# A change to a kernel

A Trainium2 kernel in raw Bass. Each change is traced through the code before it is run; then its result is given, and at the end why.

## The inputs

From the reference program:

~~~python
D_MODEL = 1024
BATCH = 1
SEQ = 256
DEPTH = 1
HEAD_DIM = 64
MIX_WIDTH = D_MODEL
ATTN_HEADS = 6
ATTN_KV_HEADS = 2
ATTN_GROUP = ATTN_HEADS // ATTN_KV_HEADS
ATTN_WIDTH = ATTN_HEADS * HEAD_DIM
ATTN_KV_WIDTH = ATTN_KV_HEADS * HEAD_DIM
WINDOW = 128
BLOCK_Q = 128
N_BUCKETS = 32
MAX_EXACT = N_BUCKETS // 2
MAX_DISTANCE = WINDOW
RWKV_HEADS = 6
RWKV_HEAD_DIM = 64
RWKV_WIDTH = RWKV_HEADS * RWKV_HEAD_DIM
D_DECAY_LORA = 32
D_AAA_LORA = 32
D_MV_LORA = 16
D_GATE_LORA = 64
RWKV_SHIFT_COLS = 3 * RWKV_WIDTH + D_DECAY_LORA + D_AAA_LORA + D_GATE_LORA
MEM_TOKENS = 256
MEM_HEADS = 4
MEM_WIDTH = MIX_WIDTH - ATTN_WIDTH - RWKV_WIDTH
IN_BASE = ATTN_WIDTH + 2 * ATTN_KV_WIDTH + RWKV_SHIFT_COLS + MEM_WIDTH
D_FF = 2816
CONV_WIDTH = 3
EPS = 1e-6
GN_EPS = 64e-5
L2_EPS = 1e-12
MOBA_HEADS = 8
MOBA_HEAD_DIM = 64
MOBA_BLOCK = 256
MOBA_TOPK = 3
MOBA_Q_CHUNK = 64
DIFF_HEADS = 4
DIFF_HEAD_DIM = 64
ATTN_Q_BLOCK = 128
ROPE_THETA = 10000.0
N_GROUPS = 4
EXPERT_TOPK = 2
def setup_inputs(seed=0):
    out = dict(first_inputs(seed))
    for name, value in second_inputs(seed + 1).items():
        if name != "x":
            out[name + "_2"] = value
    return out
def setup_inputs(seed=0):
    import zlib
    import numpy as np
    out = dict(_drawn_inputs(seed))
    spreads = {}
    factors = {'attn_q_norm': 3.748,
     'attn_k_norm': 3.945,
     'attn_sinks': 8.0,
     'rwkv_w2': 2.744,
     'rwkv_k_k': 3.917,
     'rwkv_ln_b': 7.286,
     'mem_norm_g': 5.857,
     'mem_q_norm': 8.0,
     'mem_k_norm': 8.0,
     'conv_b': 3.394,
     'b_ada_2': 3.362,
     'norm1_g_2': 8.0,
     'lambda_q1_2': 8.0,
     'lambda_k1_2': 8.0,
     'lambda_q2_2': 3.106,
     'lambda_k2_2': 7.409,
     'diff_subln_g_2': 8.0,
     'norm2_g_2': 7.447,
     'b_group_2': 8.0,
     'b_expert_2': 22.271,
     'final_g_2': 8.266}
    for name, (base, spread) in spreads.items():
        noise = np.random.default_rng([zlib.crc32(name.encode()), seed]).standard_normal(out[name].shape)
        drawn = base * np.exp(spread * noise) if base else spread * noise
        out[name] = jnp.asarray(drawn.astype(out[name].dtype))
    for name, factor in factors.items():
        out[name] = (out[name] * factor).astype(out[name].dtype)
    return out
~~~

## The kernel

This version passes the check below. Parts that the changes do not touch are left out, as marked.

~~~python
import math
import numpy as np
import concourse.bass as bass
from concourse import mybir
T = 256
D = 1024
NEG = -1.0e30
LAM0 = 0.8 - 0.6 * math.exp(-0.3 * 0)
NSLOT = 32
NE = 32
def const_layout():
    names = [("ident", 128), ("ones", 128), ("cos", 256), ("sin", 256),
# ... lines 13 to 15 left out
    at, off = {}, 0
    for n, w in names:
        at[n] = (off, w)
# ... lines 19 to 21 left out
    at, width = const_layout()
# ... lines 23 to 74 left out
SEMS = ["par", "par1", "par2", "x_io", "mem", "cst", "cst2", "bias", "gb", "rt", "done", "go0", "go1", "go2",
        *[f"ring{i}" for i in range(10)],
        "pc", "par_v", "nsc", "nve", "npe", "nhi", "nlo", "ht1", "ft2", "fs_v", "fs_a",
        "rp", "rp_sb", "shift", "qp", "qk_sb", "sv_sb", "bias_mm", "bias_v", "band", "lam",
        "hs_mm", "hs_v", "hs_r", "rq_mm", "rq", "qn_mm", "qn", "cp", "ada_k", "ada_d", "ada_w", "ada_sum", "ada", "md",
# ... lines 80 to 88 stand in the diff
                                                "dn", "os", "cb", "y")], "first", "f_a", "f_v"]
class Count:
# ... lines 91 to 97 left out
        self.eng, self.seen = eng, {}
    def wait_ge(self, sem, value):
        if self.seen.get(id(sem), 0) < value:
            self.eng.wait_ge(sem, value)
            self.seen[id(sem)] = value
def block_kernel(nc, A, out):
    from contextlib import ExitStack
    F = mybir.dt.float32
    R = mybir.dt.float32r
# ... lines 107 to 110 left out
    MUL, ADD, SUB, MAX, MIN, EQ = ALU.mult, ALU.add, ALU.subtract, ALU.max, ALU.min, ALU.is_equal
    CL, CW = const_layout()
    CA, CT = CL["bo"][0], CL["turn"][0]
    BASE = 16512
    ctx = ExitStack()
    with ctx:
        s = {n: ctx.enter_context(nc.semaphore("s_" + n)) for n in SEMS}
        def sb(name, off, n, dt=F):
            if off + n > 53208:
                raise ValueError(name)
            return nc.alloc_sbuf_tensor_at(name, [128, n], dt, offset=BASE + 4 * off)[:, :]
        def v(ap, n):
            return ap.rearrange("p (n t) -> p n t", n=n)
        def bc(ap, shape):
            return ap.to_broadcast(shape)
        psum_all = ctx.enter_context(nc.psum_tensor("ps", [128, 4096], F))[:, :]
        psum = [psum_all[:, 512 * i:512 * i + 512] for i in range(8)]
        scratch = nc.dram_tensor("bias_scratch", [6, 384], F, kind="Internal")
        RB, P1 = 12288, 31904
# ... lines 130 to 154 left out
        cat = sb("cat", 41264, 2048)
# ... lines 156 to 162 left out
        Zf = sb("zf", 50848, 1536)
# ... lines 164 to 174 left out
        slotr = [sb(f"wr{i}", 4096 * i, 4096, R) for i in range(3)]
# ... lines 176 to 189 left out
        MK = sb("mk", RB, 3072)
        Mrb = sb("mrb", RB + 3072, 1536)
        MBd = sb("mbd", RB + 4608, 768)
        Moff = sb("moff", RB + 5376, 768)
        XZ = sb("xz", RB + 6144, 1536)
        T1 = sb("t1", RB + 7680, 768)
        rhs_b = sb("rhs", RB + 8448, 384)
        sa_b = sb("sa", RB + 8832, 384)
        ysq = sb("ysq", RB + 9216, 384)
        acc67 = sb("acc67", 51376, 1024)
# ... lines 200 to 206 stand in the diff
        Ub = [sb(f"ub{i}", 49328 + 1024 * i, 1024) for i in range(2)]
        xn2 = sb("xn2", 47264, 2048)
# ... lines 209 to 211 left out
        rot = [sb("rot0", 42144, 512), sb("rot1", 49312, 512)]
# ... lines 213 to 215 left out
        om = [sb(f"om{z}", 49824 + 1024 * z, 1024, R) for z in range(2)]
# ... lines 217 to 244 left out
        C = {n: cst[:, o:o + w] for n, (o, w) in CL.items() if o < CA}
# ... lines 246 to 295 left out
        def wcols(ap, c0, n, at=0):
# ... lines 297 to 301 left out
        class Chunk:
            def __init__(self, name, parts, slot_no, before, tok):
                self.name, self.parts, self.slot_no, self.before, self.tok = name, parts, slot_no, before, tok
                self.ap = SLOTS[slot_no]
        SLOTS = slot + more
        chunks, held, counts = {}, {}, [0] * 10
        def place(name, slot_no, *parts):
            counts[slot_no] += 16 * len(parts)
# ... lines 310 to 316 stand in the diff
            return ("ada", i), wcols(w_ada, 512 * i, 512)
        for slot_no, (name, part) in [(0, (("in", 0), wcols(w_in[512:1024, :], 1664, 512, 2048))), (1, (("in", 1), wcols(w_in, 1024, 512))),
# ... lines 319 to 322 left out
            place(name, slot_no, part)
# ... lines 324 to 327 left out
        late = [*[(("up", i), (wcols(w_up, 256 * i, 256), wcols(w_up, 2816 + 256 * i, 256, 2048))) for i in range(11)],
                *[(("down", i), (wcols(w_dn[512 * i:min(512 * i + 512, 2816), :], 0, 1024),)) for i in range(6)],
                *[(("in2", i), (wcols(w_in2, 512 * c, 512),)) for i, c in enumerate(ORD2)],
                (("pm", 0), (wcols(A["w_proj_moba_2"][0, :, :], 0, 1024),)), (("pd", 0), (wcols(A["w_proj_diff_2"][0, :, :], 0, 1024),)),
                *[(("out2", i), (wcols(w_o2, 512 * i, 512),)) for i in range(2)]]
        for i, (name, parts) in enumerate(late):
            if i == 11:
                for n in range(8, 12):
# ... lines 336 to 342 stand in the diff
                    (lambda sl: sl, A["w_down_2"][0, e, :, :].rearrange("(p c) n -> p (c n)", c=4))]
        order = [(e_, z) for e_ in range(NE - 2) for z in range(3)] + [(NE - 2, 0), (NE - 2, 1), (NE - 1, 0), (NE - 1, 1), (NE - 2, 2)]
        RUNS = [(40608, 1024), (45032, 1024), (24576 + o_ + 512, 512), (26880, 512), (46384, 384), (24576 + CL["sin"][0], 640)]
        runs = [sb(f"run{i}", o, n) for i, (o, n) in enumerate(RUNS)]
# ... lines 347 to 351 left out
        def run_columns(a, b):
            got, at = [], 0
            for run, (o, n) in zip(runs, RUNS):
                lo, hi = max(a, at), min(b, at + n)
# ... lines 356 to 377 left out
        def half_w(j):
            k = halves[j][1].shape[1]
            n = halves[j][1].shape[2]
            return [sp_r[j % 3][z][:, 0:k * n].rearrange("p (k n) -> p k n", k=k) for z in range(2)]
# ... lines 382 to 395 left out
        free = {b: [] for b in range(8)}
        kv, ka, kp_ = Count(), Count(), Count()
        def take(q, b):
            for w in free[b]:
                q.wait_ge(*w)
            return psum[b]
        def mm(q, o, l, r, start=True, stop=True):
            return q.eng.matmul(o, l, r, start=start, stop=stop, skip_group_check=True)
# ... lines 404 to 406 left out
        def mm3(q, o, l, r, start, stop):
            mm(q, o, l[0], r[0], start, False)
            mm(q, o, l[0], r[1], False, False)
            return mm(q, o, l[1], r[0], False, stop)
        PAR = [(0, 0, 16), (0, 16, n_first), (1, 0, 128), (2, 0, n_par - 256)]
        def par_pe(q, i, b):
            r, _, n = PAR[i]
# ... lines 414 to 478 left out
        def norm_ve(q, n, src, dst, after=(), hs=(0, 1), order=None):
# ... lines 480 to 494 left out
        def feat_pe(q, n, src, freed, hs=(0, 1)):
            for h in hs:
                for k in range(0, 8, 4):
# ... lines 498 to 505 left out
                    t.then_inc(s["npe"], 1)
                    free[b] = [freed(2 * h + k // 4)]
        def feat_ve(q, n, dst, gcol, sem, parts=None, hs=(0, 1)):
            e = q.eng
            for h in hs:
                for k in range(0, 8, 4):
                    i = 2 * h + k // 4
                    o = v(dst, 8)[:, k:k + 4, 128 * h:128 * h + 128]
                    q.wait_ge(s["npe"], 4 * n + i + 1)
                    e.tensor_tensor(o, v(psum[FB[n][i]], 4), bc(gcol[:, k:k + 4].unsqueeze(2), [128, 4, 128]), MUL).then_inc(s[sem], 1)
# ... lines 516 to 522 stand in the diff
                for k in range(0, 8, 4):
                    i = 2 * h + k // 4
                    sl = (slice(None), slice(k, k + 4), slice(128 * h, 128 * h + 128))
                    q.wait_ge(s[sem], per * (i + 1))
                    q.eng.activation(v(parts[0], 8)[sl], v(src, 8)[sl], ACT.Copy).then_inc(s["nhi"], 1)
# ... lines 528 to 532 left out
        def proj_pe(q, o, w, c0, act_v, ks=range(8)):
# ... lines 534 to 537 left out
        W_HI = {9: 0, 4: 1, 5: 3, 6: 2, ("q", 0): 1, ("q", 1): 5, 0: 4, 1: 0}
# ... lines 539 to 544 left out
        def whole(ch, c0, r=False):
            return (slotr if r else slot)[ch.slot_no].rearrange("p (k n) -> p k n", k=8)[:, :, c0:c0 + 128]
        def w_hi_sc(q, w):
            ch, c0 = w_of(w)
            q.wait_ge(*ch.tok)
# ... lines 550 to 557 left out
            q.eng.activation(v(w_hi[W_HI[w]], 8), whole(ch, c0), ACT.Copy).then_inc(s["nhi"], 1)
        def w_lo_ve(q, w):
            ch, c0 = w_of(w)
            q.wait_ge(s["nhi"], HI_AT[w])
            q.eng.tensor_tensor(whole(ch, c0, True), whole(ch, c0), v(w_hi[W_HI[w]], 8).bitcast(F), SUB).then_inc(s["nlo"], 1)
        def piece(a, i):
            return v(a, 8)[:, 4 * (i % 2):4 * (i % 2) + 4, 128 * (i // 2):128 * (i // 2) + 128]
        def h_hi_sc(q):
            for i in range(4):
                q.wait_ge(s["ht1"], i + 1)
                q.eng.activation(piece(hT_hi, i), piece(hT1, i), ACT.Copy).then_inc(s["nhi"], 1)
        def h_lo_ve(q):
            for i in range(4):
                q.wait_ge(s["nhi"], i + 1)
                q.eng.tensor_tensor(piece(hT_lo, i), piece(hT1, i), piece(hT_hi, i).bitcast(F), SUB).then_inc(s["nlo"], 1)
        def split_pe(q, o, w, ks):
            ch, c0 = w_of(w)
            q.wait_ge(s["nlo"], HI_AT[w])
            hi, lo = v(w_hi[W_HI[w]], 8), whole(ch, c0, True)
# ... lines 577 to 624 left out
        QPAIRS = [(0, 1, ("in", 0), 256, 3), (2, 3, ("in", 3), 0, 1), (4, 5, ("in", 3), 256, 2), (6, 7, ("kv", 0), 0, 0)]
# ... lines 626 to 628 left out
        def qpair_pe(q, n):
            i, _, name, c0, b = QPAIRS[n]
# ... lines 631 to 635 left out
            for z in range(4):
                h = z // 2
                o, ks = psum[b][:, 256 * h:256 * h + 256], range(4 * (z % 2), 4 * (z % 2) + 4)
# ... lines 639 to 643 left out
        def qpair_sc(q, n):
            i, _, _, _, b = QPAIRS[n]
# ... lines 646 to 887 left out
        UNITS = [("mem", pr, blk) for pr in range(2) for blk in range(2)] + [("win", pr, blk) for pr in range(3) for blk in range(2)]
        NA = len(UNITS)
        A1_STEPS = 3 * NA + 6
        catv = v(cat, 8)
# ... lines 892 to 909 left out
        def attn_pe(q, g):
# ... lines 911 to 921 left out
            if u is not None:
                kind, pr, blk, nk, w, P, st = unit1_of(u)
                if kind == "mem":
                    qt, ks = qkv[:, pr, :], [hrow(qkv[:, 6 + pr, :], h) for h in range(2)]
                else:
                    qt, ks = qkv[:, 2 + pr, :], [hrow(qkv[:, 5, :] if (2 * pr + h) // 3 == h else kb, h) for h in range(2)]
# ... lines 928 to 1013 left out
        RKEYS = [("lo", p, i) for p in range(3) for i in range(3)] + [("kk", i) for i in range(3)]
        RKEYS += [("vt", c) for c in range(2)] + [("bt", z) for z in range(2)] + [("bs", i) for i in range(3)]
        RKEYS += [("g", c, i, z) for c in range(2) for i in range(3) for z in range(2)] + [("d", k) for k in range(4)] + [("off", z) for z in range(2)] + [("rhs0",)]
        for lv in range(1, 6):
            RKEYS += [(k, lv, a) for k in "tu" for a in range(2)]
        RKEYS += [("t6", 0), ("t6", 1), ("u6", 0), ("u6", 1), ("sa", 0), ("st",), ("y", 0), ("rhs1",), ("sa", 1), ("tr", 0), ("y", 1), ("tr", 1)]
        RN = {k: n + 1 for n, k in enumerate(RKEYS)}
# ... lines 1021 to 1040 left out
        XZs = XZ.rearrange("p (s z t) -> p s z t", s=12, z=2)
        T1s, MBs, Mos = v(T1, 12), v(MBd, 12), v(Moff, 12)
        Zfs = v(Zf, 12)
        bsv, ggv = v3(bs), v3(gg)
        su_iu = cst[:, CL["SU"][0]:CL["SU"][0] + 256]
        LO, HI = slice(0, 64), slice(64, 128)
# ... lines 1047 to 1053 left out
        def of_block(ap, c):
            return ap.rearrange("p (z c i) t -> p z c i t", z=2, c=2)[:, :, c, :, :]
# ... lines 1056 to 1149 left out
        def bsum_pe(q):
            q.wait_ge(s["r_bs"], 2)
            for i in range(3):
                b = RB_["bs", i]
                mm(q, take(q, b)[:, 0:256], C["bo"], bsv[:, i, :]).then_inc(s["r_mm"], 1)
                free[b] = [(s["r_bs"], 3 + i)]
        def bonus_ve(q):
            e = q.eng
            for i in range(3):
                q.wait_ge(s["r_mm"], RN["bs", 2])
# ... lines 1160 to 1180 left out
        def vt_ve(q):
            e = q.eng
            for c in range(2):
                b = rbank("vt", c)[:, 0:384].rearrange("p (h k) -> p h k", h=6)
                m = vmu[:, 6 * c:6 * c + 6]
                q.wait_ge(s["r_mm"], RN["vt", c])
# ... lines 1187 to 1190 left out
                e.tensor_tensor(VT[:, 384 * c:384 * c + 384].rearrange("p (h k) -> p h k", h=6), b, bc(m.unsqueeze(2), [128, 6, 64]), ADD).then_inc(s["r_T"], 1)
        def bt_sc(q):
            q.wait_ge(s["band"], 3)
            for z, dst in enumerate((BT, KT_)):
                q.wait_ge(s["r_mm"], RN["bt", z])
                q.eng.activation(dst, rbank("bt", z)[:, 0:384], ACT.Copy).then_inc(s["r_bt"], 1)
        def rwkv_gp(q):
            e = q.eng
            def unit(dst, n):
                return e.tensor_copy(v(dst, n), bc(C["Ic"].unsqueeze(1), [128, n, 64]))
# ... lines 1201 to 1207 left out
            q.wait_ge(s["r_bs"], 8)
            e.memset(Mrb, 0.0).then_inc(s["r_z"], 1)
# ... lines 1210 to 1226 stand in the diff
                for i in range(3):
                    n = 3 * c + i
                    bs_ = [take(q, 4 + 2 * (n % 2) + z) for z in range(2)]
                    for k, cols in ((0, slice(0, 128)), (1, slice(128, 384))):
                        for z in range(2):
                            o = slice(64 * z, 64 * z + 64)
# ... lines 1233 to 1260 left out
            q.wait_ge(s["r_m"], 12)
# ... lines 1262 to 1269 left out
            q.wait_ge(s["r_d"], 12)
            for lv in range(1, 6):
                for a in range(2):
                    take(q, 4 + 2 * a)
                    take(q, 5 + 2 * a)
                    if lv > 1:
                        q.wait_ge(s["r_u"], 2 * lv - 3 + a)
# ... lines 1277 to 1298 left out
            q.wait_ge(s["r_of"], 2)
            for c in range(2):
# ... lines 1301 to 1303 left out
                q.wait_ge(s["r_u"], 10)
# ... lines 1305 to 1310 left out
            for c in range(2):
                b = take(q, 6 + c)
                q.wait_ge(s["r_t"], 11 + c)
# ... lines 1314 to 1335 left out
            def solve(c, b):
                for z, i in PAIRS64:
                    t = mm(q, b[:, 64 * (3 * z + i):64 * (3 * z + i) + 64], Zfs[:, slot_of(c, z, i), :], rhs_b[:, 64 * (3 * z + i):64 * (3 * z + i) + 64])
# ... lines 1339 to 1341 left out
            for n, (z, i) in enumerate(PAIRS64):
                o = 64 * z
                mm(q, st[o:o + 64, 64 * i:64 * i + 64], KT_[:, 128 * i + o:128 * i + o + 64], VTv[:, 0, i, o:o + 64], i == 0, False)
# ... lines 1345 to 1351 stand in the diff
            free[6] = [(s["r_sa"], 1)]
            yield
            q.wait_ge(s["r_u"], 12)
# ... lines 1355 to 1361 left out
            q.wait_ge(s["r_sa"], 1)
# ... lines 1363 to 1372 left out
            q.wait_ge(s["r_st"], 3)
# ... lines 1374 to 1377 left out
            q.wait_ge(s["r_rhs"], 3)
# ... lines 1379 to 1384 left out
            over_state(y1_at, (0,), 1, False).then_inc(s["r_ys"], 1)
            yield
            def turn(c, b):
                take(q, b)
                pace(q, b, 2)
                q.wait_ge(s["r_yv"], 4 * c + 4)
# ... lines 1391 to 1396 left out
            q.wait_ge(s["r_ys"], 1)
            over_state(y1_at, (1,), 1, False)
            q.wait_ge(s["r_sa"], 2)
# ... lines 1400 to 1462 left out
        def rwkv_ve(q):
            e = q.eng
            def spread_of(c):
                ss = yss[:, 12 * c:12 * c + 6]
                q.wait_ge(s["r_ya"], 2 * c + 1)
                e.tensor_reduce(ss, ysq.rearrange("p (h k) -> p h k", h=6), AX.X, ADD).then_inc(s["r_yv"], 1)
                q.wait_ge(s["r_yv"], 4 * c + 1)
                e.tensor_scalar(ss, ss, 1.0 / 64, 64e-5, MUL, ADD).then_inc(s["r_yv"], 1)
                q.wait_ge(s["r_yv"], 4 * c + 2)
                e.reciprocal(ss, ss).then_inc(s["r_yv"], 1)
            def norm(c, b):
                o = b[:, 0:384].rearrange("p (h k) -> p h k", h=6)
                q.wait_ge(s["r_ya"], 2 * c + 2)
                e.tensor_tensor(yn[c].rearrange("p (h k) -> p h k", h=6), o, bc(yss[:, 12 * c + 6:12 * c + 12].unsqueeze(2), [128, 6, 64]), MUL).then_inc(s["r_yv"], 1)
            def gate(c, b):
                q.wait_ge(s["r_mm"], RN["tr", c])
                t = slice(128 * c, 128 * c + 128)
                for i in range(3):
                    e.scalar_tensor_tensor(out=bsv[:, i, t], in0=b[:, 128 * i:128 * i + 128], scalar=col("rwkv_ln_w", i), in1=bsv[:, i, t],
                                           op0=MUL, op1=ADD).then_inc(s["r_n"], 1)
                q.wait_ge(s["r_n"], 4 * c + 3)
                q.wait_ge(s["r_lo"], 12)
                e.tensor_tensor(bsv[:, :, t], bsv[:, :, t], ggv[:, :, t], MUL).then_inc(s["r_n"], 1)
            q.wait_ge(s["r_z"], 6)
            for c in range(2):
                for i in range(3):
                    for z in range(2):
                        sl = slot_of(c, z, i)
                        b = psum[4 + 2 * ((3 * c + i) % 2) + z]
                        q.wait_ge(s["r_mm"], RN["g", c, i, z])
                        e.copy_predicated(MK[:, 256 * sl:256 * sl + 256], i32(su_iu), b[:, 128:384])
                        e.copy_predicated(Mrb[:, 128 * sl:128 * sl + 128], i32(C["IU"]), b[:, 0:128]).then_inc(s["r_m"], 1)
                    yield
            for k in range(4):
                b = psum[4 + k][:, 0:384].rearrange("p (s z t) -> p s z t", s=3, z=2)
                sl = slice(3 * k, 3 * k + 3)
                q.wait_ge(s["r_mm"], RN["d", k])
                q.wait_ge(s["r_z"], 7)
                for dst, mask, z in ((MBs[:, sl, :], C["SUc"], 0), (XZs[:, sl, 1, :], C["L1Tc"], 0), (XZs[:, sl, 0, :], C["LMc"][:, 0:64], 1)):
                    e.copy_predicated(dst, bc(i32(mask).unsqueeze(1), [128, 3, 64]), b[:, :, z, :]).then_inc(s["r_d"], 1)
# ... lines 1503 to 1505 left out
            for lv in range(1, 6):
                lm = bc(i32(C["LMc"][:, 64 * lv:64 * lv + 64]).unsqueeze(1).unsqueeze(1), [128, 2, 3, 64])
# ... lines 1508 to 1514 stand in the diff
                yield
                yield
            for c in range(2):
                q.wait_ge(s["r_mm"], RN["t6", c])
                e.tensor_copy(of_block(T1s[HI, :, :], c), psum[4 + c][HI, 0:384].rearrange("p (z i t) -> p z i t", z=2, i=3)).then_inc(s["r_t"], 1)
# ... lines 1520 to 1525 left out
            q.wait_ge(s["r_mm"], RN["st",])
            q.wait_ge(s["r_E"], 13)
            for i in range(3):
                e.tensor_scalar(st_b[:, 64 * i:64 * i + 64], psum[4][:, 64 * i:64 * i + 64], E1v[:, i, 0, 128:129], eM[:, 2 * i + 1:2 * i + 2],
                                MUL, MUL).then_inc(s["r_st"], 1)
# ... lines 1531 to 1539 left out
            yield
            norm(1, psum[7])
# ... lines 1542 to 1568 stand in the diff
            for n, _ in enumerate(qpair_pe(q, 3)):
                if n == 1:
# ... lines 1571 to 1644 left out
        def half_done(j):
            if j == 32:
                return s["dn_mm"], 4
            if j < 53:
                return s["half_mm"], j + 1 if j < 32 else j
            if j < 57:
                return s["mg_mm"], 2 * (j - 53) + 2
            return s["o2_mm"], (1, 2, 3, 5)[j - 57]
        def ksplit(j):
            k = halves[j][1].shape[1]
            return slice(0, k // 2), slice(k // 2, k)
        def split_sc(q, j, pieces=(0, 1)):
            if j >= len(halves):
# ... lines 1658 to 1664 stand in the diff
        def split_ve(q, j, pieces=(0, 1)):
            if j >= len(halves):
                return
            src, w = halves[j][1], half_w(j)
            for z in pieces:
                ks = ksplit(j)[z]
                q.wait_ge(s["hi"], 2 * j + z + 1)
                q.eng.tensor_tensor(w[1][:, ks, :], src[:, ks, :], w[0][:, ks, :].bitcast(F), SUB).then_inc(s["split"], 1)
        def proj3(q, o, w, c0, act_p, k_n, rdy=lambda k: ()):
            for k in range(k_n):
                for sem, n in rdy(k):
                    q.wait_ge(sem, n)
                t = mm3(q, o, [p[:, k, c0:c0 + 128] for p in w], [a[:, k, :] for a in act_p], k == 0, k == k_n - 1)
            return t
# ... lines 1679 to 1684 left out
        def fshift_ve(q, n, dst, gcol, shift, parts=None, hs=(0, 1), between=None):
            for h in hs:
                for z in range(2):
# ... lines 1688 to 1690 left out
                    if z == 0:
                        q.wait_ge(s["npe"], 4 * n + i + 1)
                        for k in range(4):
                            t = q.eng.tensor_scalar(v(dst, 8)[:, k, 128 * h:128 * h + 128], v(psum[FB[n][i]], 4)[:, k, :],
                                                    gcol[:, k:k + 1], shift[:, k:k + 1], MUL, ADD)
# ... lines 1696 to 1702 stand in the diff
                for z in range(2):
                    i = 2 * h + z
                    o = v(dst, 8)[:, 4 * z:4 * z + 4, 128 * h:128 * h + 128]
                    if z == 1:
                        q.wait_ge(s["npe"], 4 * n + i + 1)
# ... lines 1708 to 1712 left out
                    if parts is not None:
                        q.wait_ge(s["fs_a" if z else "fs_v"], 2 * (n - 3) + h + 1)
                        q.eng.activation(v(parts[0], 8)[:, 4 * z:4 * z + 4, 128 * h:128 * h + 128], o, ACT.Copy).then_inc(s["nhi"], 1)
        hp = [v(p, 8) for p in hb]
# ... lines 1717 to 1719 left out
        def up_pe(q):
            for j in range(22):
# ... lines 1722 to 1728 stand in the diff
            e = q.eng
            for i in range(11):
                U, Uc = v(Uz[i % 2], 4), v(Ub[i % 2], 4)
                for z in range(2):
# ... lines 1733 to 1739 stand in the diff
                    q.wait_ge(s["u_ev"], 2 * i + n // 2 + 1)
                    e.activation(Uc[:, n, :], U[:, n, 2:258], ACT.Identity, scale=col("conv_w", 88 + g), bias=col("conv_b", g)).then_inc(s["u_c"], 1)
                q.wait_ge(s["u_v"], 9 * i + 4)
                e.activation(Uc[:, 0:2, :], Uc[:, 0:2, :], ACT.Silu).then_inc(s["u_s"], 1)
                q.wait_ge(s["u_v"], 9 * i + 9)
                e.activation(ap_[0][:, 2 * i:2 * i + 2, :], Uc[:, 0:2, :], ACT.Copy).then_inc(s["a_hi"], 1)
        def up_ve(q):
            e = q.eng
            for i in range(11):
# ... lines 1749 to 1751 left out
                for n, g in enumerate((2 * i, 2 * i + 1, 22 + 2 * i, 23 + 2 * i)):
                    q.wait_ge(s["u_c"], 4 * i + n + 1)
                    e.scalar_tensor_tensor(out=Uc[:, n, :], in0=U[:, n, 1:257], scalar=col("conv_w", 44 + g), in1=Uc[:, n, :], op0=MUL, op1=ADD).then_inc(s["u_v"], 1)
                    q.wait_ge(s["u_v"], 9 * i + 2 * n + 1)
                    e.scalar_tensor_tensor(out=Uc[:, n, :], in0=U[:, n, 0:256], scalar=col("conv_w", g), in1=Uc[:, n, :], op0=MUL, op1=ADD).then_inc(s["u_v"], 1)
                q.wait_ge(s["u_s"], i + 1)
                q.wait_ge(s["u_v"], 9 * i + 8)
                e.tensor_tensor(Uc[:, 0:2, :], Uc[:, 0:2, :], Uc[:, 2:4, :], MUL).then_inc(s["u_v"], 1)
                q.wait_ge(s["a_hi"], i + 1)
                e.tensor_tensor(ap_[1][:, 2 * i:2 * i + 2, :], Uc[:, 0:2, :], ap_[0][:, 2 * i:2 * i + 2, :].bitcast(F), SUB).then_inc(s["a_lo"], 1)
        def ft3(i):
            return s["fs_a" if i % 2 else "fs_v"], i // 2 + 1
        def down_pe(q, between):
            for b in DB:
                take(q, b)
            def part(c, h, z):
# ... lines 1768 to 1772 left out
            for c in range(4):
                q.wait_ge(s["a_lo"], 2 * c + 2)
                for z in range(2):
                    q.wait_ge(s["split"], 2 * (22 + 2 * c + z) + 2)
                    part(c, 0, z)
                    part(c, 1, z).then_inc(s["half_mm"], 1)
            q.wait_ge(s["a_lo"], 11)
            for h in range(2):
                for z in range(2):
                    q.wait_ge(s["split"], 2 * (30 + z) + 2)
                    t = part(4, h, z)
                    if h:
                        t.then_inc(s["half_mm"], 1)
                if h:
                    between()
                q.wait_ge(s["split"], 2 * 32 + 2)
                for z in range(2):
                    part(5, h, z).then_inc(s["dn_mm"], 1)
# ... lines 1791 to 1803 left out
                q.eng.tensor_tensor(o, psum[DB[2 * h + z]], o, ADD).then_inc(s["x_ffn"], 1)
# ... lines 1805 to 1833 left out
        SEQ = [(0, 0), (0, 1), (1, 0), (1, 1), (0, 2), (0, 3), (1, 2), (1, 3)] + [(g // 4, g % 4) for g in range(8, 84)]
# ... lines 1835 to 1850 left out
        def rotate_gp(q, h):
            r, src = ROPES.index(h), q_half(h)
            q.wait_ge(s["q_ev"], h + 1)
            if r > 1:
                q.wait_ge(s["rope"], 3 * r - 3)
            for o, i in ((0, 32), (32, 0), (64, 96), (96, 64)):
                q.eng.dma_start(rot[r % 2][o:o + 32, :], src[i:i + 32, :]).then_inc(s[f"rot{r % 2}"], 16)
        def proj2_pe(q):
            for g in PIECES:
                h, part = SEQ[g]
# ... lines 1861 to 1865 left out
                if h < 20:
                    j, b = 33 + h, psum[p_bank(h)]
                    if part < 2:
# ... lines 1869 to 1875 stand in the diff
                        if ORD2[h // 2] in (2, 5):
                            t = mm3(q, o, [a[:, k, 128 * n:128 * n + 128] for a in hp], [p[:, k, :] for p in w], k == 0, k == 7)
                        else:
                            t = mm3(q, o, [p[:, k, 128 * n:128 * n + 128] for p in w], [a[:, k, :] for a in hp], k == 0, k == 7)
                    if part == 3:
                        t.then_inc(s["half_mm"], 1)
                        free[p_bank(h)] = [(s["q_ev"], h + 1)]
# ... lines 1883 to 1896 left out
                if u is not None:
                    kind, pr, blk, nk, w, P = unit2_of(u)
                    qt, kt = (Qv[0], Qv[1]) if kind == "moba" else (Qv[3], Qv[4])
                    q.wait_ge(s["rope"], 12 if kind == "moba" else 24)
# ... lines 1901 to 1907 left out
                if u is not None:
# ... lines 1909 to 1911 left out
                    q.wait_ge(s["q_ev"], 2 if kind == "moba" else 12)
# ... lines 1913 to 2006 left out
                    e.tensor_tensor(rtv, rtv, sinb, MUL).then_inc(s["rope"], 1)
                    e.tensor_tensor(qv, qv, cosb, MUL).then_inc(s["rope"], 1)
                    q.wait_ge(s["rope"], 3 * r + 2)
                    e.tensor_tensor(qv, qv, rtv, ADD).then_inc(s["rope"], 1)
# ... lines 2011 to 2208 left out
        PARTS = [(0, range(0, 4), 4, 2), (1, range(0, 4), 0, 4), (1, range(4, 6), 1, 6), (0, range(4, 8), 6, 8), (1, range(6, 8), 2, 10)]
        def part_of(n):
            h, ks, b, _ = PARTS[n]
            return v(ht3, 8)[:, ks[0]:ks[-1] + 1, 128 * h:128 * h + 128], v(psum[b], 4)[:, 0:len(ks), :]
        def part_pe(q, n):
            h, ks, b, done = PARTS[n]
# ... lines 2215 to 2364 left out
        def moe_pe(q, table, first):
# ... lines 2366 to 2388 left out
            def gate_up(e_):
# ... lines 2390 to 2394 left out
                split = ("ex", e_, 3) in table
# ... lines 2396 to 2736 left out
        def _(e):
# ... lines 2738 to 2741 left out
            e.dma_start(in_a(chunks["in", 0].ap), in_a_src).then_inc(s["in_a"], 16)
# ... lines 2743 to 2745 left out
            for ch in (chunks[name] for name in names):
# ... lines 2747 to 2755 left out
                if ch.name == ("ex", 3, 0):
                    q.wait_ge(s["nsc"], 20)
                    q.wait_ge(s["rt_v"], LG)
                    free_runs = chunks["ex", 3, 1]
                    for dst, src in free_runs.parts[:-1]:
                        e.dma_start(dst(free_runs.ap), src).then_inc(free_runs.tok[0], 16)
                if ch.name == ("ex", 3, 1):
                    q.wait_ge(s["rt_mm"], 5)
                    for dst, src in ch.parts[-1:]:
                        e.dma_start(dst(ch.ap), src).then_inc(ch.tok[0], 16)
                    continue
# ... lines 2767 to 2773 stand in the diff
                    q.wait_ge(s["ada"], 6)
                    q.wait_ge(s["x_mix"], 10)
                    q.wait_ge(s["rt_mm"], 4)
                    q.wait_ge(s["nsc"], 21)
                elif ch.slot_no == 7:
                    q.wait_ge(s["mg_mm"], 4)
                    q.wait_ge(s["od_lo"], 4)
                if ch.slot_no == 6:
                    for w in ALL2 if ch.name[0] == "ex" else [(s["r_n"], 8), (s["a1_c"], NA)]:
                        q.wait_ge(*w)
                for dst, src in ch.parts:
                    e.dma_start(dst(ch.ap), src).then_inc(ch.tok[0], 16)
# ... lines 2786 to 2792 left out
        def _(e):
# ... lines 2794 to 2827 left out
            band_sc(q)
            bt_sc(q)
# ... lines 2830 to 2842 stand in the diff
            down_sc(q)
            rdy3 = [[(s["x_ffn"], 2)], [(s["x_ffn"], 4)]]
            norm_sc(q, 3, x, rdy3, psum_all[:, 3072:4096], (0,))
            split_sc(q, 33)
            split_sc(q, 34, (0,))
            fshift_sc(q, 3, ht2, mods[:, 0:8], modc[:, 0:8], hb, (0,))
            later_squares_sc(q, 3, x, [(s["x_ffn"], 3), (s["x_ffn"], 4)], psum_all[:, 1024:2048])
            split_sc(q, 34, (1,))
# ... lines 2851 to 2868 left out
        def _(e):
# ... lines 2870 to 2908 left out
            bonus_ve(q)
            first = ada_ve(q, 1)
# ... lines 2911 to 2927 stand in the diff
            late_ada = ada_late_ve(q)
            down_ve(q, late_ada)
            xffn_ve(q, 0)
            norm_ve(q, 3, x, xn2, hs=(0,))
            split_ve(q, 33)
            q.wait_ge(s["md"], 1)
            fshift_ve(q, 3, ht2, mods[:, 0:8], modc[:, 0:8], hb, (0,), lambda: xffn_ve(q, 1))
            split_ve(q, 34, (0,))
# ... lines 2936 to 2955 left out
        def _(e):
# ... lines 2957 to 2962 left out
            q.wait_ge(*chunks["in", 1].tok)
# ... lines 2964 to 2966 left out
            q.wait_ge(s["rp"], 4)
            e.dma_start(gb[0], bc(A["b_ada_2"][:, 2048:3072], [128, 1024])).then_inc(s["gb"], 16)
# ... lines 2969 to 2979 stand in the diff
            for n in range(6, 9):
                ada_late_gp(q, n)
# ... lines 2982 to 2989 left out
        def _(e):
# ... lines 2991 to 3034 left out
            bsum_pe(q)
            for _ in qpair_pe(q, 1):
# ... lines 3037 to 3044 stand in the diff
            for i in range(2):
                adasum_pe(q, i, psum[7][:, 4 * i:4 * i + 4])
# ... lines 3047 to 3079 left out
~~~

## The check

Each version is built for the chip and then run in the instruction-level simulator with its race detector on. The run must end, and the outputs must be finite and agree with the reference within bounds. A version can fail by a data race, a semaphore race, a deadlock, NaN or inf, wrong values, a read of memory that it has not written, or a refusal by the build. The simulator fills memory that was never written with NaN and refuses most reads of bytes that still belong to an earlier tile. The race detector takes semaphore waits and drains, with what follows from them, as order. Queue order serves between TensorE's matmuls and transposes, except in the row-tile case below; on another engine it does not order a compute instruction's write after an earlier compute instruction's read, whatever the distance. It also counts as data races, when nothing orders them, two engines on one PSUM bank and 32-partition quadrant, reads included; two matmuls from different row tiles of one tiling mode into one bank and quadrant; and two Pool instructions in which different Q7 cores both read or both write the same 16 partitions, the cores being counted from each operand's start partition. A wait on an engine's compute instruction covers its earlier compute instructions. Most reads of SBUF or PSUM bytes last written under another tensor's name are refused, padding included.

## Change 1, to the kernel above

~~~diff
--- before.py
+++ after.py
@@ -80,9 +80,9 @@
         *["a1_" + n for n in ("sc", "mx", "e", "n", "tr", "pt", "o", "c")],
         *["t_" + n for n in ("sc", "mx", "e", "n", "tr", "pt", "o", "c", "l")],
         "r_z", "r_mm", "in_a", "r_l2", "r_lo", "r_kk", "r_kp", "r_L", "r_E", "r_AR", "r_bs", "r_T", "r_bt",
-        "r_m", "r_d", "r_of", "r_t", "r_u", "r_i", "r_zf", "r_rhs", "r_sa", "r_st", "r_ys",
-        "r_ya", "r_yv", "r_n", "wo_mm", "x1",
-        "hi", "split", "half_mm", "u_z", "u_ev", "u_c", "u_v", "u_s", "a_hi", "a_lo", "dn_mm", "x_ffn", "q_ev", "rot0", "rot1", "rope",
+        "r_m", "r_d", "r_of", "r_t", "r_u", "gp_fill", "r_rhs", "r_sa", "r_st", "r_ys",
+        "r_ya", "r_yv", "r_n", "wo_hi", "wo_lo", "wo_mm", "x1",
+        "hi", "split", "half_mm", "u_ev", "u_c", "u_v", "u_s", "a_hi", "a_lo", "dn_mm", "x_ffn", "q_ev", "rot0", "rot1", "rope",
         "od_sq", "mg_mm", "mg_v", "mg_hi", "mg_lo", "od_mm", "od_n", "od_hi", "od_lo", "o2_mm", "x_mix",
         "rt_mm", "rt_v", "rt_x", "rt_e", "rt_w",
         *["m_" + n for n in ("P", "g_mm", "xg_v", "xg_a", "pw_v", "pw_t", "pw", "gu", "sg", "hh", "tr", "ht",
@@ -200,7 +200,10 @@
         acc = [sb(f"acc{i}", o, 512) for i, o in enumerate((43568, 52400, 44080, 47264, 47776, 48288))]
         acc += [acc67[:, 0:512], acc67[:, 512:1024]]
         xn1 = sb("xn1", RB + 8192, 2048)
-        sp_r = [[sb(f"sp{i}{z}", RB + 4096 * i + 2048 * z, 2048, R) for z in range(2)] for i in range(3)]
+        SP_AT = (4096, 0, 8192)
+        sp_r = [[sb(f"sp{i}{z}", RB + SP_AT[i] + 2048 * z, 2048, R) for z in range(2)] for i in range(3)]
+        wo_hi0, wo_hi0_7, wo_hi1 = sb("woh0", RB + 4608, 3584, R), sb("woh07", 29088, 512, R), sb("woh1", RB, 4096, R)
+        cat_hi, cat_lo = sb("cath", 49312, 2048, R), sb("catl", 44592, 2048, R)
         hb = [sb(f"hb{z}", P1 + 2048 * z, 2048, R) for z in range(2)]
         ab = [sb(f"ab{z}", 36000 + 5632 * z, 5632, R) for z in range(2)]
         Uz = [sb(f"uz{i}", 47264 + 1032 * i, 1032) for i in range(2)]
@@ -310,7 +313,7 @@
             chunks[name] = Chunk(name, parts, slot_no, held.get(slot_no), (s[f"ring{slot_no}"], counts[slot_no]))
             held[slot_no] = name
         NVEC = 6
-        FIRST_PARTS = 12
+        FIRST_HI, FIRST_LO = 18, 14
         def ada_done(i):
             return (s["ada_d"], 8 * i) if i else (s["ada_k"], 15)
         def ada(i):
@@ -336,7 +339,7 @@
                     chunks["ada", n] = Chunk(("ada", n), [ada_rows(n, a, b) for a, b in ADA_ROWS], 1, held[1], (s["ada_w"], 48 * (n - 7)))
                     held[1] = ("ada", n)
             place(name, (2, 0, 1)[i % 3] if i < 11 else 1 if name == ("out2", 1) else 2 * (i % 2), *parts)
-        EXS = (6, 8, 0, 7, 2, 1, 4, 5, 3, 9)
+        EXS = (6, 8, 0, 7, 2, 1, 3, 5, 4, 9)
         def expert_parts(e):
             return [(lambda sl: v(sl, 8), A["w_gate_2"][0, e, :, :].rearrange("(p k) n -> p k n", p=128)),
                     (lambda sl: v(sl, 8), A["w_up_2"][0, e, :, :].rearrange("(p k) n -> p k n", p=128)),
@@ -516,7 +519,7 @@
                 if parts is not None:
                     for k in range(0, 8, 4):
                         hi, lo = (v(p, 8)[:, k:k + 4, 128 * h:128 * h + 128] for p in parts)
-                        q.wait_ge(s["nhi"], FIRST_PARTS + 4 * (n - 2) + 2 * h + k // 4 + 1)
+                        q.wait_ge(s["nhi"], FIRST_HI + 4 * (n - 2) + 2 * h + k // 4 + 1)
                         e.tensor_tensor(lo, v(dst, 8)[:, k:k + 4, 128 * h:128 * h + 128], hi.bitcast(F), SUB).then_inc(s["nlo"], 1)
         def hi_sc(q, n, src, parts, sem, per, hs=(0, 1)):
             for h in hs:
@@ -1210,17 +1213,17 @@
             e.memset(MBd, 0.0).then_inc(s["r_z"], 1)
             ada_gp(q)
             q.wait_ge(s["r_mm"], RN["off", 1])
-            e.memset(Zf, 0.0).then_inc(s["r_zf"], 1)
+            e.memset(Zf, 0.0).then_inc(s["gp_fill"], 1)
             for lv in range(1, 5):
                 for a in range(2):
                     q.wait_ge(s["r_mm"], RN["u", lv, a])
-                    e.tensor_copy(T1s[:, 6 * a:6 * a + 6, :], bc(C["Ic"].unsqueeze(1), [128, 6, 64])).then_inc(s["r_i"], 1)
+                    e.tensor_copy(T1s[:, 6 * a:6 * a + 6, :], bc(C["Ic"].unsqueeze(1), [128, 6, 64])).then_inc(s["gp_fill"], 1)
             q.wait_ge(s["r_u"], 10)
-            q.wait_ge(s["r_i"], 8)
-            e.tensor_copy(Zfs[LO, :, LO], XZs[LO, :, 1, :]).then_inc(s["r_zf"], 1)
+            q.wait_ge(s["gp_fill"], 9)
+            e.tensor_copy(Zfs[LO, :, LO], XZs[LO, :, 1, :]).then_inc(s["gp_fill"], 1)
             for c in range(2):
-                q.wait_ge(s["r_zf"], 2 + c)
-                e.tensor_copy(of_block(Zfs[HI, :, HI], c), of_block(XZs[HI, :, 1, :], 1 - c)).then_inc(s["r_zf"], 1)
+                q.wait_ge(s["gp_fill"], 10 + c)
+                e.tensor_copy(of_block(Zfs[HI, :, HI], c), of_block(XZs[HI, :, 1, :], 1 - c)).then_inc(s["gp_fill"], 1)
         def rwkv_pe(q):
             q.wait_ge(s["r_AR"], 8)
             for c in range(2):
@@ -1345,7 +1348,7 @@
             y0 = take(q, 5)
             y_values(0, y0)
             yield
-            q.wait_ge(s["r_zf"], 4)
+            q.wait_ge(s["gp_fill"], 12)
             q.wait_ge(s["r_u"], 11)
             q.wait_ge(s["r_rhs"], 1)
             solve(0, take(q, 6))
@@ -1508,7 +1511,7 @@
                 for a in range(2):
                     q.wait_ge(s["r_mm"], RN["t", lv, a])
                     if lv > 1:
-                        q.wait_ge(s["r_i"], 2 * lv - 3 + a)
+                        q.wait_ge(s["gp_fill"], 2 * lv - 2 + a)
                     e.copy_predicated(twin(T1, a).rearrange("p a (s t) -> p a s t", s=3), lm,
                                       twin_banks(a, 192).rearrange("p a (s t) -> p a s t", s=3)).then_inc(s["r_t"], 1)
                     yield
@@ -1542,27 +1545,74 @@
             yield
             gate(1, psum[5])
             yield
-        def wout_pe(q, h):
-            if h == 0:
+        WO = [(0, 1), (0, 0), (1, 0), (1, 1)]
+        def wo_raw(c):
+            return v(chunks["out", c].ap, 8)
+        def wo_hi(c, k):
+            if c == 0 and k == 7:
+                return wo_hi0_7
+            return (v(wo_hi1, 8) if c else v(wo_hi0, 7))[:, k, :]
+        def wo_low(c):
+            return v(slotr[chunks["out", c].slot_no], 8)
+        def wout0_gp(q):
+            e, raw = q.eng, wo_raw(0)
+            q.wait_ge(*chunks["out", 0].tok)
+            q.wait_ge(s["r_mm"], RN["u6", 1])
+            for n in range(4):
+                for k in (2 * n, 2 * n + 1):
+                    e.tensor_copy(wo_hi(0, k), raw[:, k, :]).then_inc(s["wo_hi"], 1)
+                for k in (2 * n, 2 * n + 1):
+                    q.wait_ge(s["wo_hi"], k + 1)
+                    e.tensor_tensor(wo_low(0)[:, k, :], raw[:, k, :], wo_hi(0, k).bitcast(F), SUB).then_inc(s["wo_lo"], 1)
+        def wout1_gp(q):
+            e, raw = q.eng, wo_raw(1)
+            q.wait_ge(s["wo_mm"], 1)
+            for k in range(8):
+                q.wait_ge(s["nhi"], 15 + k // 2)
+                e.tensor_tensor(wo_low(1)[:, k, :], raw[:, k, :], wo_hi(1, k).bitcast(F), SUB).then_inc(s["wo_lo"], 1)
+        def wout1_sc(q):
+            q.wait_ge(*chunks["out", 1].tok)
+            q.wait_ge(s["r_mm"], RN["y", 1])
+            for n in range(4):
+                ks = slice(2 * n, 2 * n + 2)
+                q.eng.activation(v(wo_hi1, 8)[:, ks, :], wo_raw(1)[:, ks, :], ACT.Copy).then_inc(s["nhi"], 1)
+        def cat_half(a, h):
+            return v(a, 8)[:, :, 128 * h:128 * h + 128]
+        def cat_sc(q, h):
+            q.wait_ge(s["a1_c"], NA)
+            q.wait_ge(s["r_n"], 4 * h + 4)
+            q.wait_ge(s["r_mm"], RN["y", 1])
+            q.eng.activation(cat_half(cat_hi, h), cat_half(cat, h), ACT.Copy).then_inc(s["nhi"], 1)
+        def cat_ve(q, h):
+            q.wait_ge(s["nhi"], 13 + h)
+            q.eng.tensor_tensor(cat_half(cat_lo, h), cat_half(cat, h), cat_half(cat_hi, h).bitcast(F), SUB).then_inc(s["nlo"], 1)
+        def wout_pe(q, n):
+            h, c = WO[n]
+            b = 2 * h + c
+            if n == 0:
                 q.wait_ge(s["a1_c"], NA)
-            q.wait_ge(s["r_n"], 4 * h + 4)
-            for c in range(2):
-                w = v(chunks["out", c].ap, 8)
-                q.wait_ge(*chunks["out", c].tok)
-                b = 2 * h + c
-                take(q, b)
-                for k in range(8):
-                    t = mm(q, psum[b], catv[:, k, 128 * h:128 * h + 128], w[:, k, :], k == 0, k == 7)
-                    if k % 4 == 3 and k < 7:
-                        yield
-                t.then_inc(s["wo_mm"], 1)
-                free[b] = [(s["x1"], b + 1)]
-                yield
-        def wout_ve(q, h, cs=(0, 1)):
-            for c in cs:
-                o = x[:, h, 512 * c:512 * c + 512]
-                q.wait_ge(s["wo_mm"], 2 * h + c + 1)
-                q.eng.tensor_tensor(o, psum[2 * h + c], o, ADD).then_inc(s["x1"], 1)
+                q.wait_ge(s["r_n"], 4)
+                q.wait_ge(*chunks["out", 1].tok)
+            else:
+                q.wait_ge(s["nlo"], 13 + h)
+            take(q, b)
+            for k in range(8):
+                o = slice(128 * h, 128 * h + 128)
+                if n == 0:
+                    t = mm(q, psum[b], catv[:, k, o], wo_raw(1)[:, k, :], k == 0, k == 7)
+                else:
+                    q.wait_ge(s["wo_lo"], 8 * c + k + 1)
+                    t = mm3(q, psum[b], [v(a, 8)[:, k, o] for a in (cat_hi, cat_lo)], [wo_hi(c, k), wo_low(c)[:, k, :]], k == 0, k == 7)
+                if k == 3:
+                    yield
+            t.then_inc(s["wo_mm"], 1)
+            free[b] = [(s["x1"], n + 1)]
+            yield
+        def wout_ve(q, n):
+            h, c = WO[n]
+            o = x[:, h, 512 * c:512 * c + 512]
+            q.wait_ge(s["wo_mm"], n + 1)
+            q.eng.tensor_tensor(o, psum[2 * h + c], o, ADD).then_inc(s["x1"], 1)
         def beside_pe(q):
             yield from qpair_pe(q, 2)
             rq_pe(q, 1)
@@ -1658,7 +1708,7 @@
                 return
             name, src = halves[j]
             q.wait_ge(*chunks[name].tok)
-            q.wait_ge(*(half_done(j - 3) if j > 2 else (s["npe"], 12) if j == 2 else (s["r_n"], 8)))
+            q.wait_ge(*(half_done(j - 3) if j > 2 else (s["npe"], 12) if j == 2 else (s["wo_mm"], 3 + j)))
             for z in pieces:
                 ks = ksplit(j)[z]
                 q.eng.activation(half_w(j)[0][:, ks, :], src[:, ks, :], ACT.Copy).then_inc(s["hi"], 1)
@@ -1696,7 +1746,7 @@
                         t.then_inc(s["fs_v"], 1)
                     if parts is not None:
                         hi, lo = (v(p, 8)[:, 4 * z:4 * z + 4, 128 * h:128 * h + 128] for p in parts)
-                        q.wait_ge(s["nhi"], FIRST_PARTS + 4 * (n - 2) + i + 1)
+                        q.wait_ge(s["nhi"], FIRST_HI + 4 * (n - 2) + i + 1)
                         q.eng.tensor_tensor(lo, v(dst, 8)[:, 4 * z:4 * z + 4, 128 * h:128 * h + 128], hi.bitcast(F), SUB).then_inc(s["nlo"], 1)
         def fshift_sc(q, n, dst, gcol, shift, parts=None, hs=(0, 1)):
             for h in hs:
@@ -1722,7 +1772,7 @@
                 q.wait_ge(s["split"], 2 * j + 2)
                 b = take(q, UBANK[j])
                 for h in range(2):
-                    t = proj3(q, b[:, 256 * h:256 * h + 256], half_w(j), 128 * h, hp, 8, lambda k: [(s["nlo"], FIRST_PARTS + 3 + k // 4)])
+                    t = proj3(q, b[:, 256 * h:256 * h + 256], half_w(j), 128 * h, hp, 8, lambda k: [(s["nlo"], FIRST_LO + 3 + k // 4)])
                 t.then_inc(s["half_mm"], 1)
                 free[UBANK[j]] = [(s["u_ev"], j + 1)]
         def up_sc(q):
@@ -1733,7 +1783,7 @@
                     j = 2 * i + z
                     split_sc(q, j + 3)
                     q.wait_ge(s["half_mm"], j + 1)
-                    q.wait_ge(s["u_z"], 2)
+                    q.wait_ge(s["gp_fill"], 14)
                     q.wait_ge(s["a_lo"], i - 1)
                     e.activation(U[:, 2 * z:2 * z + 2, 2:258], v(psum[UBANK[j]], 2), ACT.Copy).then_inc(s["u_ev"], 1)
                 for n, g in enumerate((2 * i, 2 * i + 1, 22 + 2 * i, 23 + 2 * i)):
@@ -1869,7 +1919,7 @@
                         q.wait_ge(s["split"], 2 * j + 1 + part)
                     if part == 0:
                         take(q, p_bank(h))
-                    q.wait_ge(s["nlo"], FIRST_PARTS + (5 + part if h < 2 else 8))
+                    q.wait_ge(s["nlo"], FIRST_LO + (5 + part if h < 2 else 8))
                     w, n = half_w(j), part // 2
                     o = b[:, 256 * n:256 * n + 256]
                     for k in range(4 * (part % 2), 4 * (part % 2) + 4):
@@ -2767,7 +2817,7 @@
                 if ch.before is not None:
                     q.wait_ge(*used(ch.before))
                 elif ch.slot_no in (3, 4, 5):
-                    q.wait_ge(s["o2_mm"], {4: 2, 5: 3, 3: 5}[ch.slot_no])
+                    q.wait_ge(s["o2_mm"], {3: 2, 5: 3, 4: 5}[ch.slot_no])
                 elif ch.slot_no == 8:
                     q.wait_ge(*half_done(52))
                 elif ch.slot_no == 9:
@@ -2830,13 +2880,16 @@
             va_sc(q)
             qpair_sc(q, 1)
             weave(rwkv_sc(q), beside_sc(q))
+            cat_sc(q, 0)
+            cat_sc(q, 1)
+            wout1_sc(q)
             rdy2 = [[(s["x1"], 2)], [(s["x1"], 4)]]
             norm_sc(q, 2, x, rdy2, psum_all[:, 2048:3072], (0,))
             split_sc(q, 0)
             hi_sc(q, 2, ht2, hb, "ft2", 1, (0,))
-            split_sc(q, 1)
             later_squares_sc(q, 2, x, [(s["x1"], 3), (s["x1"], 4)], psum_all[:, 2048:3072])
             later_root_sc(q, 2)
+            split_sc(q, 1)
             hi_sc(q, 2, ht2, hb, "ft2", 1, (1,))
             split_sc(q, 2)
             up_sc(q)
@@ -2911,17 +2964,20 @@
             two(first)
             two(first)
             weave(rwkv_ve(q), beside_ve(q, first))
+            cat_ve(q, 0)
+            cat_ve(q, 1)
             for i in (6, 7):
                 for _ in ada_ve(q, i):
                     pass
-                wout_ve(q, 0, (i - 6,))
+                wout_ve(q, i - 6)
             norm_ve(q, 2, x, xn1, hs=(0,))
+            wout_ve(q, 2)
             split_ve(q, 0)
             feat_ve(q, 2, ht2, col("ffn_norm_g", 0, 8), "ft2", hb, (0,))
-            split_ve(q, 1)
-            wout_ve(q, 1)
+            wout_ve(q, 3)
             later_norm_ve(q, 2, x, xn1)
             feat_ve(q, 2, ht2, col("ffn_norm_g", 0, 8), "ft2", hb, (1,))
+            split_ve(q, 1)
             mods_ve(q)
             split_ve(q, 2)
             up_ve(q)
@@ -2969,11 +3025,13 @@
             for j in range(4):
                 e.dma_start(gq[32 * j:32 * j + 32, :], bc(A["b_ada_2"][:, 5120 + 256 * j:5376 + 256 * j], [32, 256])).then_inc(s["gb"], 16)
             rwkv_gp(q)
+            wout0_gp(q)
+            wout1_gp(q)
             q.wait_ge(s["npe"], 12)
             q.wait_ge(s["ada_sum"], 6)
-            q.wait_ge(s["r_zf"], 4)
+            q.wait_ge(s["gp_fill"], 12)
             for u in Uz:
-                e.memset(v(u, 4)[:, :, 0:2], 0.0).then_inc(s["u_z"], 1)
+                e.memset(v(u, 4)[:, :, 0:2], 0.0).then_inc(s["gp_fill"], 1)
             for n in range(6):
                 ada_late_gp(q, n)
             rotate_gp(q, 2)
@@ -3037,8 +3095,12 @@
                 pass
             weave(rwkv_pe(q), beside_pe(q))
             ft2 = (lambda i: (s["ft2"], i + 1))
-            for n, _ in enumerate(wout_pe(q, 1)):
-                if n == 1:
+            for _ in wout_pe(q, 1):
+                pass
+            for _ in wout_pe(q, 2):
+                pass
+            for n, _ in enumerate(wout_pe(q, 3)):
+                if n == 0:
                     feat_pe(q, 2, xn1, ft2, hs=(0,))
             take(q, 6)
             take(q, 7)
~~~

### Trace

1. Hunks in order.
- SEMS: `r_i`, `r_zf`, `u_z` merge into `gp_fill`; `wo_hi`, `wo_lo` are new.
- `sp_r` sets 0 and 1 swap places; new float32r buffers `woh0` (RB+4608..8192), `woh07` (29088..29600), `woh1` (RB+0..4096), `cath` (49312..51360), `catl` (44592..46640).
- `FIRST_PARTS` becomes `FIRST_HI, FIRST_LO = 18, 14`, used in four waits.
- `EXS` swaps slots 3 and 4; the `o2_mm` table swaps with it.
- `rwkv_gp`, `rwkv_pe`, `rwkv_ve`: waits renumbered onto `gp_fill`.
- The output projection is rewritten: order `WO`, banks 1, 0, 2, 3, split operands made on Pool, ACT and DVE.
- `split_sc` j=0,1 waits `wo_mm` 3+j; `up_sc` waits `gp_fill` 14.
- The four engine programs call the new functions.

2. Values on `gp_fill`. Only Pool increments it: `Zf` memset 1, `T1s` copies 2..9, `Zfs` copies 10..12, `Uz` memsets 13, 14. DVE at lv=2, a=0 waits 2·2−2+0 = 2, the copy of lv=1, a=0; at lv=5, a=1 it waits 9, the last. PE's 12 and `up_sc`'s 14 match the list. Can increments land out of turn? One engine produces them all, and a wait on an instruction covers its earlier ones, so each value has one meaning.

3. Values on `nhi`, `nlo`. Before: 12 each. ACT adds `cat_sc` 13, 14 and `wout1_sc` 15..18, giving 18. DVE adds `cat_ve` 13, 14, giving 14. `wout1_gp` waits `15 + k // 2`: k=0 gives 15, k=7 gives 18, the pair holding k. `wo_lo` runs 1..8 for c=0, 9..16 for c=1, as `8 * c + k + 1` expects.

4. Is there a cycle? PE n=0 needs `a1_c`, `r_n` 4 and the chunk. Its call, at lines 1391 to 1462 or in `beside_pe`, is left out; the printed program starts at n=1, so some unchanged call drives n=0. The new generator yields twice where the old yielded four times; whether the caller tolerates that lies in lines left out. Of other engines and DMAs `wout0_gp` waits only on `RN["u6", 1]` and the chunk. `wout1_gp` needs `wo_mm` 1 and ACT's copies, which need `RN["y", 1]`, a PE step independent of them. On DVE: `wout_ve` 0, 1, norm, `wout_ve` 2, `split_ve(0)` (ACT needs `wo_mm` 3; PE n=2 needs `nlo` 14, issued earlier), `feat_ve` h=0 (PE emits `feat_pe` in the middle of n=3, needing `xn1` h=0, already issued). PE n=3 finishes without anything that DVE issues from `feat_ve` on. `split_sc(1)` waits `wo_mm` 4 and precedes nothing that n=3 needs. No cycle in the printed lines.

5. `x1`: values 1, 2 are both halves of h=0, values 3, 4 of h=1, so `rdy2` still holds. `free[b]` now uses n+1, matching `wout_ve`. DVE reads bank 1 after `wo_mm` 1 while PE writes bank 0: different banks.

6. `woh0` over old tenants. RB+4608..8192 holds `MBd`, `Moff`, `XZ` (6144..7680) and the first 512 words of `T1`. It stops at `xn1` (8192), which is why k=7 lives elsewhere. Pool waits `r_mm` ≥ `RN["u6", 1]`. Who still touches these?
- PE readers up to u6 are covered by the wait; the later printed steps use `Zfs`, `rhs_b`, `KT_`, `VT`.
- DVE writes `T1s[HI]` after `RN["t6", c]` with `r_t` 11+c; PE waits `r_t` 11+c before u6, so the write is ordered through PE.
- Pool itself reads `XZs[HI, :, 1, :]` in the last two copies of `rwkv_gp`, values 11 and 12.

7. Is Pool's own read of `XZ` ordered before Pool's write of `woh0`? The last copy (c=1) waits `gp_fill` 11 and increments to 12. Next on the queue is `wout0_gp`, whose waits are the chunk token, `RN["u6", 1]`, then `wo_hi`. `woh0` k=3, 4, 5 covers RB+6144..7680, exactly `XZ`. Queue order on Pool does not order a write after an earlier read. But a wait on an engine's compute instruction covers its earlier compute instructions: at n=0 Pool waits `wo_hi` ≥ 1 and ≥ 2, on its own copies issued after the `XZs` reads. The writes of k=2, 3 come after those waits, so the `XZ` bytes are safe. The copies k=0, 1 write RB+4608..5632 (`MBd`, part of `Moff`), not `XZ`; Pool's memset of `MBd` precedes `gp_fill` 9, on which Pool waited. The suspicion closes on `q.wait_ge(s["wo_hi"], k + 1)`.

8. Pool cores. The rule bites where different Q7 cores touch the same 16 partitions, counted from the start partition. The unordered neighbours are the `HI` copy (start 64) and the copies k=0, 1 (start 0). The `HI` copy reads and writes partitions 64..127 with cores 0..3; `e.tensor_copy(wo_hi(0, 0), raw[:, 0, :])` reads and writes partitions 64..127 with cores 4..7. Different cores both read, and both write, the same 16 partitions; the rule as stated names partitions, not bytes. The passing code respects it: it chains `gp_fill` 9, 10, 11 between copies on disjoint bytes (c=0 and c=1), and it waits `r_zf` 4 before the `Uz` memsets, which share no bytes with `Zf` (47264..49328 against 50848). So an order to value 12 is needed before the first new copy.

9. Does `RN["u6", 1]` imply `gp_fill` 12? PE's `q.wait_ge(s["gp_fill"], 12)` stands just before `solve(0, ...)`, which is `("sa", 0)`; in `RKEYS` that follows `("u6", 1)`. The u6 section's printed wait is `r_t` 11+c; the other printed waits just before it are `r_of` 2 and `r_u` 10, not Pool semaphores. The diff renames every `r_zf` wait and shows no other on PE or DVE; DVE's largest is 9. The chunk token comes from a ring DMA whose `used(ch.before)` is left out; the out chunk is loaded for an earlier free slot and nothing printed ties it to value 12. `q.wait_ge(s["gp_fill"], 12)` on Pool now comes only after `wout1_gp`. The pair is unordered.

10. Remaining places.
- `cath` overlaps `Zf` (50848..51360); `cat_sc` waits `RN["y", 1]`, later than `("sa", 1)`, the last solve.
- `woh1` overlaps `MK`, `Mrb`; same wait.
- `wo_low(1)` overwrites the raw chunk: PE's read is closed by `wo_mm` 1, ACT's by `nhi` 15+.
- `sp_r[0]` (RB+4096..8192) covers `woh0`, last read at n=2, hence `wo_mm` 3; `sp_r[1]` covers `woh1`, `wo_mm` 4. DVE's halves follow through `hi`.
- `Uz[1]` ends at 49328, 16 words into `cath`; its memsets hit offsets 48296+258·n, below 49312. `Ub`, `ab` writes follow `half_mm`, after n=3 on PE.
- Tenants at 29088 and 44592, and the addresses of slots 3 and 4, are left out.
- Pool `tensor_copy` and `tensor_tensor` with float32r outputs are new; whether the build admits them, the Trainium skill does not say.

11. Weighing. The counts agree and no cycle shows. The one fault in printed lines is the Q7 core conflict between the last `HI` copy of `rwkv_gp` and the first copy of `wout0_gp`, with no wait between them that covers `gp_fill` 12. A build refusal of float32r on Pool would come first but has no support. The forecast is a data race.

Verdict before the run: it fails with a data race (chance of passing: 30 in 100).

### Result

The version failed with a data race.

~~~text
RaceCondition: Serialization hazard (Pool instruction with Q7 core 0 reading SBUF partitions 64-79 then Pool instruction with Q7 core 4 reading SBUF partitions 64-79): the earlier instruction is Pool instruction #62 and engine Pool is only synchronized with Pool instructions through #61 when the current instruction issues; two Q7 cores both reading, or both writing, the same 16 SBUF partitions at the same time can corrupt data and hang the Pool engine (seen on trn2 hardware). Make the Pool engine wait for the earlier instruction's completion before it issues the current one.
Earlier instruction:
I-4685 :  PL TensorCopy wait:S[s_gp_fill]>=11 out=[dt.float32@zf_91_set+98752:[[1536, 64], [768, 2], [128, 3], [1, 64]]] in=[dt.float32@xz_129_set+98368:[[1536, 64], [768, 2], [128, 3], [1, 64]]]  update:S[s_gp_fill]++1
Current instruction:
I-4688 :  PL TensorCopy wait:S[s_r_mm]>=62 out=[dt.float32r@woh0_148_set:[[3584, 128], [1, 512]]] in=[dt.float32@w0_49_set:[[4096, 128], [1, 512]]]  update:S[s_wo_hi]++1
~~~

## Trying a fix

Steps 8 and 9 found this: instruction I-4685, waiting `gp_fill` 11, is the last `HI` copy, read by core 0; I-4688, waiting `r_mm` 62, is the first `woh0` copy, read by core 4. Pool must wait for 12 at the head of `wout0_gp`, where the offsets change.

~~~diff
--- before.py
+++ after.py
@@ -1557,4 +1557,5 @@
         def wout0_gp(q):
             e, raw = q.eng, wo_raw(0)
+            q.wait_ge(s["gp_fill"], 12)
             q.wait_ge(*chunks["out", 0].tok)
             q.wait_ge(s["r_mm"], RN["u6", 1])
~~~

The wait for 12 covers all of `rwkv_gp`'s fills before any copy that starts at partition 0. Its increments come from earlier Pool instructions, so no cycle or count changes. The later Pool compute instructions in `wout0_gp`, `wout1_gp` and the `Uz` memsets all start at partition 0 and need no such wait. The remaining risk is a fault hidden behind this one, mainly at 29088 or 44592, whose tenants are left out; passing is more likely than not. Chance of passing: 77 in 100.

The patched version passed the check.

The run confirms that the wait for 12 closes the reported pair; it was no run on a chip. It cures the fault and gives up only the overlap of that pair. "Must wait for 12 at the head of `wout0_gp`" is too strong: any place on Pool between the last `HI` copy and the first `woh0` copy would do. "Before any copy that starts at partition 0" is false: the `T1s` copies start there and come earlier. The hidden fault feared at 29088 or 44592 was a guess at left-out lines.

## Why change 1 failed

The deciding rule comes from the check and the message: two Pool instructions in which different Q7 cores both read the same 16 partitions need an order, even where they share no bytes. Before the change, `q.wait_ge(s["r_zf"], 4)` stood ahead of the `Uz` memsets. The message reports corruption and hangs on trn2 (not run here). The Trainium skill, "GPSIMD Engine Reference", agrees that consecutive Pool instructions are no barrier between cores.

The trace in hindsight. The forecast of a data race was right. Steps 8 and 9 decided it. One sentence of step 8 is wrong: the passing kernel has no `gp_fill` (its waits there are `r_i` 8 and `r_zf` 2 and 3), and the c=0 and c=1 copies both start at partition 64, so the same cores serve them and the chain between them is no example of the rule. The `r_zf` 4 wait before the `Uz` memsets is one, and the forecast does not depend on the slip.

Step 9 rested partly on the left-out `used(ch.before)`; the message shows that the chunk token gives no order to value 12. Steps 4 and 10 left open the caller of `wout_pe` at n=0, the tenants at 29088 and 44592, slots 3 and 4, and float32r outputs on Pool. The patched version differs from the failing one by one wait and passed, so these hold for the build and the simulator only. The trace named no second fault, and none showed.

To carry over. When new Pool compute is inserted after a Pool instruction that starts at another partition, check whether different Q7 cores both read or both write the same 16 partitions in the two. If they do, the later one must be ordered after the earlier, by a Pool wait on that instruction or on a later compute instruction of its own, by a Pool drain, or by what follows from such waits and drains, even with disjoint bytes. Check also whether the insertion lands ahead of the wait that used to give this order.
